# A change to a kernel

A Trainium2 kernel in raw Bass. Each change is traced through the code before it is run; then its result is given, and at the end why.

## The inputs

From the reference program:

~~~python
D_MODEL = 1024
BATCH = 1
SEQ = 256
DEPTH = 2
PLE_DIM = 256
GRID_W = 64
NA_HEADS = 8
NA_HEAD_DIM = 64
NA_ROWS = 8
NA_COLS = 16
NA_BAND = 2 * NA_COLS
NA_NCB = GRID_W // NA_COLS
NA_WIDTH = NA_HEADS * NA_HEAD_DIM
MLA_HEADS = 8
MLA_NOPE = 64
MLA_ROPE = 32
MLA_V = 64
MLA_Q_LORA = 768
MLA_KV_LORA = 256
MLA_WIDTH = MLA_HEADS * MLA_V
ROPE_THETA = 10000.0
Q_BLOCK = 128
N_IN = 3 * NA_WIDTH + MLA_Q_LORA + MLA_KV_LORA + MLA_ROPE + 2 * D_MODEL
D_FF = 2816
N_EXPERTS = 8
TOP_K = 2
D_FF_EXPERT = 3584
N_DENSE = (DEPTH + 1) // 2
N_MOE = DEPTH // 2
DEEPNORM_ALPHA = (2 * DEPTH) ** 0.25
DEEPNORM_BETA = (8 * DEPTH) ** -0.25
LN_EPS = 1e-5
RMS_EPS = 1e-6
MASK_VALUE = -1e30
DEPTH_2 = 1
HEAD_DIM = 64
N_HEADS_A = 4
N_HEADS_C = 4
N_HEADS_D = 4
CONV_CH = 4 * HEAD_DIM
CONV_K = 3
MIX_WIDTH = (N_HEADS_A + N_HEADS_C + N_HEADS_D) * HEAD_DIM + CONV_CH
N_GROUPS = MIX_WIDTH // HEAD_DIM
BLOCK = 128
CMP_LEN = 32
CMP_STRIDE = 16
CMP_HIDDEN = 256
SEL_BLOCK = 64
N_SELECT = 16
def setup_inputs(seed=0):
    out = dict(first_inputs(seed))
    for name, value in second_inputs(seed + 1).items():
        if name != "x":
            out[name + "_2"] = value
    return out
def setup_inputs(seed=0):
    import zlib
    import numpy as np
    out = dict(_drawn_inputs(seed))
    spreads = {}
    factors = {'b_gate': 8.0,
     'q_norm_g': 8.0,
     'w_uq': 2.714,
     'kv_norm_g': 8.0,
     'na_rpb': 8.0,
     'moe_b_router': 3.648,
     'b_gate_2': 8.0,
     'g_q_nsa_2': 8.0,
     'g_k_cmp_2': 8.0,
     'g_k_slc_2': 8.0,
     'g_k_win_2': 8.0,
     'pe_k_cmp_2': 7.783,
     'g_q_dil_2': 8.0,
     'g_k_dil_2': 8.0,
     'g_out_2': 3.729,
     'g_ffn_2': 4.663}
    for name, (base, spread) in spreads.items():
        noise = np.random.default_rng([zlib.crc32(name.encode()), seed]).standard_normal(out[name].shape)
        drawn = base * np.exp(spread * noise) if base else spread * noise
        out[name] = jnp.asarray(drawn.astype(out[name].dtype))
    for name, factor in factors.items():
        out[name] = (out[name] * factor).astype(out[name].dtype)
    return out
~~~

## The kernel

This version passes the check below. Parts that the changes do not touch are left out, as marked.

~~~python
from contextlib import ExitStack
import numpy as np
import concourse.bass as bass
from concourse import mybir
from concourse.alu_op_type import AluOpType as ALU
F32 = mybir.dt.float32
F32R = mybir.dt.float32r
I32 = mybir.dt.int32
U32 = mybir.dt.uint32
ACT = mybir.ActivationFunctionType
AX_X = mybir.AxisListType.X
P = 128
SEQ = 256
QT = SEQ // P
D = 1024
DT = D // P
LAYERS = 2
HD = 64
ALPHA = (2 * LAYERS) ** 0.25
# ... lines 20 to 26 left out
QLT, KVLT = Q_LORA // P, KV_LORA // P
# ... lines 28 to 32 left out
NOPE_TILES, ROPE_TILES = MLA_H * NOPE // P, MLA_H * ROPE // P
LAYER_D = QLT + KVLT + 4 + 1 + NOPE_TILES + 2
# ... lines 35 to 37 left out
FT = FF // P
EXPERTS, FFE = 8, 3584
# ... lines 40 to 58 left out
SLOPES_A, SLOPES_D = SLOPES[0::2], SLOPES[1::2]
SLOTS, SLOT = 7, 4096
# ... lines 61 to 67 left out
        for _ in range(2):
# ... lines 69 to 82 left out
MOE_ORDER = moe_order()
# ... lines 84 to 87 left out
SHORTS = 6
# ... lines 89 to 102 left out
    out, at = {}, 0
# ... lines 104 to 114 left out
def shape_constants():
# ... lines 116 to 157 left out
    put2("dist_cmp", np.where(dc >= 0, dc, far))
    put2("vis_cmp", dc >= 0)
# ... lines 160 to 166 stand in the diff
        def sb(name, shape, dt=F32):
            base_of[name] = -(-nc.sbuf_base // 32) * 32
            return ctx.enter_context(nc.sbuf_tensor(name, shape, dt))
        def parts(name, of, shape, first=0):
            return nc.alloc_sbuf_tensor_at(name, shape, F32R, offset=base_of[of] + 4 * first)
        def sem(name):
            return ctx.enter_context(nc.semaphore(name))
# ... lines 174 to 176 left out
        work = sb("work", [P, DT, SEQ])
# ... lines 178 to 183 left out
        std = sb("std", [P, 2, SEQ])
# ... lines 185 to 198 left out
        def tiles(ap, n):
            return ap.rearrange("p (t s) -> p t s", t=n)
        def const(name):
            return consts[:, slice(*CONST_AT[name])]
        def param(name):
            return params[:, slice(*PARAM_AT[name])]
        ring_lo = [parts(f"weights_rest{i}", "weight_ring", [P, SLOT], SLOT * i) for i in range(SLOTS)]
        q_na, k_na, v_na, v_mla = [tiles(a, n) for a, n in zip(cut(arena_gate, [1024] * 4), (4, 4, QT, QT))]
# ... lines 207 to 212 stand in the diff
        q_nope, q_rope, k_nope, k_rope = cut(arena_mla, [NOPE_TILES * SEQ, ROPE_TILES * SEQ, NOPE_TILES * SEQ, SEQ])
        q_nope, q_rope, k_nope = tiles(q_nope, NOPE_TILES), tiles(q_rope, ROPE_TILES), tiles(k_nope, NOPE_TILES)
        o_na, o_mla = [tiles(a, 4) for a in cut(arena_o, [1024, 1024])]
# ... lines 216 to 224 left out
        ff_w = [parts(f"ffn_weights_short{b}", "arena_gate", [P, 2048], 2048 * (1 - b)) for b in range(2)]
# ... lines 226 to 279 left out
        act_ps = [ctx.enter_context(nc.psum_tensor(f"act_ps{i}", [P, 512], F32)) for i in range(2)]
        dve_ps = [ctx.enter_context(nc.psum_tensor(f"dve_ps{i}", [P, 512], F32)) for i in range(2)]
        job_ps = [ctx.enter_context(nc.psum_tensor(f"job_ps{i}", [P, 512], F32)) for i in range(4)]
        score_ps, turn_ps, out_ps = job_ps[0:2], job_ps[2], job_ps[3]
        acc_ps = job_ps
# ... lines 285 to 293 left out
        dve_tile_ready, dve_tile_done = sem("dve_tile_ready"), sem("dve_tile_done")
        down_used = sem("down_used")
# ... lines 296 to 299 left out
        merged_short, merged_split = sem("merged_short"), sem("merged_split")
        act_w_short, pool_w_short, dve_w_short = sem("act_w_short"), sem("pool_w_short"), sem("dve_w_short")
# ... lines 302 to 312 stand in the diff
        scores_ready, max_ready, exp_done = sem("scores_ready"), sem("max_ready"), sem("exp_done")
        probs_ready, probsT_ready, probsT_copied = sem("probs_ready"), sem("probsT_ready"), sem("probsT_copied")
# ... lines 315 to 323 left out
        last_y, last_scattered, turn_added = [sem(f"last_y{i}") for i in range(2)], sem("last_scattered"), sem("turn_added")
# ... lines 325 to 336 left out
        group_normed, mix_ready, x_mixed = sem("group_normed"), sem("mix_ready"), sem("x_mixed")
        x_mixed_squared = sem("x_mixed_squared")
        out_ready, out_stored = sem("out_ready"), sem("out_stored")
        def panel(w, c0, c1):
            return w[:, c0:c1].rearrange("(k p) n -> p k n", p=P)
        def halves(src):
            k, n = src.shape[1], src.shape[2]
            def dmas(slot):
                dst = slot[:, 0:k * n].rearrange("p (k n) -> p k n", k=k)
                h = k // 2
                return [(dst[:, 0:h, :], src[:, 0:h, :]), (dst[:, h:k, :], src[:, h:k, :])]
            return dmas
# ... lines 349 to 353 left out
        def two_panels(w, c0):
            return pair_block(w, w, c0 // 256, c0 // 256 + 1)
# ... lines 356 to 358 left out
        def ple_block(l):
            def dmas(slot):
                return [(tiles(slot[:, 0:2 * D], 2), panel(t["w_ple"][l], 0, D)),
                        (tiles(slot[:, 2 * D:2 * D + 2 * SEQ], 2),
                         t["p"][l].rearrange("(k p) s -> p k s", p=P))]
            return dmas
        def ffn_plan(w1, w3, w2, f_tiles):
            return [(pair_block(w1, w3, i, i), "AADD") if kind == "pair" else
                    (down_block(w2, i, f_tiles), "W" * (min(4, f_tiles - 4 * i) // 2)) for kind, i in ffn_order(f_tiles)]
# ... lines 368 to 380 left out
        def layer_plan(l):
            w = t["w_in"][l]
            out = [(halves(panel(w, COL_LAT + c0, COL_LAT + c1)), "D" * ((c1 - c0) // P)) for c0, c1 in lat_blocks(l)]
            out += [(two_panels(w, COL_Q), "AAAA"), (two_panels(w, COL_K), "DDDD"), (None, "AA"),
                    (halves(panel(w, COL_ROPE, COL_ROPE + P)), "D"), (two_panels(w, COL_V), "AA"),
                    (halves(panel(t["w_uq"][l], 0, 384)), "AAA"), (halves(panel(t["w_uq"][l], 384, 768)), "AAA"),
# ... lines 387 to 394 stand in the diff
            if not l:
                out += [(None, "AAAA")]
# ... lines 397 to 414 left out
        for i, what in enumerate(("DDAAA", "AA", "AA", "AAAA", "AA", "AA")):
# ... lines 416 to 419 left out
        ffn_first.append(loads_of(plan))
        plan += [(None, "A")] + ffn_plan(t["w_gate_2"], t["w_up_2"], t["w_down_2"], FFT2)
        blocks, n, tiles_before = [], Counts(), []
# ... lines 423 to 434 stand in the diff
            units = []
# ... lines 436 to 442 stand in the diff
            units = []
# ... lines 444 to 449 left out
        def layer_unit_split(l, i):
            if i in POOL_UNITS:
                return pool_w_split, len(POOL_UNITS) * l + POOL_UNITS.index(i) + 1
            return dve_w_split, len(DVE_UNITS) * l + DVE_UNITS.index(i) + 1
# ... lines 454 to 497 left out
        block = ctx.enter_context(nc.Block())
# ... lines 499 to 558 left out
        def _(pool):
# ... lines 560 to 570 left out
            for l in range(LAYERS):
# ... lines 572 to 575 left out
                for i in POOL_UNITS:
                    block, c, _ = units[i]
                    half = slice(c * 2048, (c + 1) * 2048)
                    if i >= 2:
                        pool.wait_ge(*weights_landed(block))
                        pool.wait_ge(*units[i - 2][2])
                        nc.gpsimd.tensor_copy(ff_w[i % 2][:, :], ring[:, block % SLOTS, half]).then_inc(pool_w_short, 1)
# ... lines 583 to 585 left out
                    nc.gpsimd.tensor_tensor(ring_lo[block % SLOTS][:, half], ring[:, block % SLOTS, half], ff_w[i % 2][:, :],
# ... lines 587 to 593 stand in the diff
                for i in range(QT):
                    pool.wait_ge(moe_unit_done, (base + EXPERTS - 1) * UNITS + ROWS_FETCHED[i] - SHORTS)
                    pool.wait_ge(y_stored, 16 * ((EXPERTS - 1) * (turn + 1) + 1))
                    pool.wait_ge(x_rows_turned, base + EXPERTS)
# ... lines 598 to 629 left out
            def step(ins):
                nonlocal steps
                steps += 1
                ins.then_inc(conv_step, 1)
                pool.wait_ge(conv_step, steps)
# ... lines 635 to 648 left out
        def _(pe):
# ... lines 650 to 662 left out
            def dve_bank():
                i = n.d
                n.d += 1
                if i >= 2:
                    pe.wait_ge(dve_tile_done, i - 1)
                return dve_ps[i % 2]
            def product(out, lhs, rhs, first=True, last=True, after=None):
                for k in range(len(lhs)):
                    if after:
                        pe.wait_ge(*after(k))
                    m = nc.tensor.matmul(out, lhs[k], rhs[k], start=first and k == 0, stop=last and k == len(lhs) - 1)
                return m
            def cols(w, c0, c1):
                return [w[:, k, c0:c1] for k in range(w.shape[1])]
            def feature_tiles(what, w, rhs, tile=P, after=None):
                for j in range(w.shape[2] // tile):
                    out = act_bank() if what == "A" else dve_bank()
                    m = product(out[0:tile, 0:SEQ], cols(w, j * tile, (j + 1) * tile), rhs, after=after if j == 0 else None)
                    m.then_inc(act_tile_ready if what == "A" else dve_tile_ready, 1)
            def k_tiles(a, k=DT):
# ... lines 683 to 703 stand in the diff
                            m.then_inc(rows_turned, 1)
            def normed_x(k):
                return lambda i: (x_ready, DT * (k - 1) + i + 1)
            def attention(first, pairs, fill):
                def scores(p):
                    two = jobs[2 * p:2 * p + 2]
                    if p >= 1:
                        pe.wait_ge(exp_done, 2 * p)
                    if two[0]["normed"]:
                        pe.wait_ge(*two[0]["normed"])
# ... lines 714 to 737 left out
                def values(p):
                    two = jobs[2 * p:2 * p + 2]
# ... lines 740 to 745 left out
                            m = nc.tensor.matmul(out_ps[j["at"], p % 2 * SEQ:(p % 2 + 1) * SEQ], j["v"][i], probsT[0:ks, b, i, :],
                                                 start=i == 0, stop=i == tiles_k - 1)
# ... lines 748 to 758 left out
            def split_product(out, w, at, x_parts, after=None):
                short, rest = w
                for k in range(DT):
                    if after:
                        pe.wait_ge(*after(k))
                    for i, (a, x_part) in enumerate(((short, 0), (short, 1), (rest, 0))):
# ... lines 765 to 778 stand in the diff
                    block, c, _ = layer_units(l)[i]
                    pe.wait_ge(*layer_unit_split(l, i))
                    short, rest = tiles(ff_w[i % 2][:, :], 4), tiles(ring_lo[block % SLOTS][:, c * 2048:(c + 1) * 2048], 4)
                    if c == 0:
                        banks = [act_bank(), act_bank()]
                    for r, bank in enumerate(banks):
                        for k in range(4):
                            if i < 6 and r == 0:
                                pe.wait_ge(*after(4 * c + k))
# ... lines 788 to 802 left out
                            m = nc.tensor.transpose(bank[:, k * P:(k + 1) * P], x[:, 4 * half + k, i * P:(i + 1) * P], const("ident"))
                        m.then_inc(act_tile_ready, 1)
            def swiglu(f_tiles, after, by_rows=False):
                units = ffn_units(f_tiles, n)
                for u, (kind, block, c, pair, _) in enumerate(units):
                    pe.wait_ge(ffn_w_split, n.unit + u + 1)
                    half = slice(c * 2048, (c + 1) * 2048)
                    short, rest = ff_w[u % 2][:, :], ring_lo[block % SLOTS][:, half]
                    if kind == "w2":
                        pe.wait_ge(ffn_h_ready, n.pair + pair + 1)
                        short, rest = tiles(short, 2), tiles(rest, 2)
# ... lines 814 to 904 left out
                            m = nc.tensor.transpose(job_ps[0][0:CAP, i * P:(i + 1) * P], pick_gate[:, i, :], const("ident"))
# ... lines 906 to 938 left out
            for l in range(LAYERS):
                xs = k_tiles(x)
                for i, (c0, c1) in enumerate(lat_blocks(l)):
                    feature_tiles("D", weights(DT, c1 - c0, landed=l + i > 0), xs,
                                  after=None if i else normed_x(2 * l) if l else first_pieces)
# ... lines 944 to 958 left out
                norm_sum(const("ones"), k_tiles(z, QLT))
# ... lines 960 to 976 left out
                    feature_tiles("A", weights(QLT, 384), k_tiles(lat, QLT))
# ... lines 978 to 985 left out
                nc.tensor.matmul(dve_bank()[:, 0:SEQ], const("turn"), k_unturned, start=True, stop=True)\
                    .then_inc(dve_tile_ready, 1)
                heads_w = []
                def heads_tiles(o, j0, j1):
                    for j in range(j0, j1):
                        product(dve_bank()[:, 0:SEQ], cols(heads_w[-1], j * P, (j + 1) * P), k_tiles(o, 4)).then_inc(dve_tile_ready, 1)
                def beside_pair(p):
                    if p < layer_pairs:
                        if p % 2 == 0:
                            heads_w.append(weights(DT, 512))
                        for j in (2 * p, 2 * p + 1):
                            product(act_bank()[:, 0:SEQ], cols(heads_w[-1], j % 4 * P, (j % 4 + 1) * P), xs).then_inc(act_tile_ready, 1)
# ... lines 998 to 1002 left out
                heads_tiles(o_na, 2, DT)
# ... lines 1004 to 1011 stand in the diff
                def embedding(j0, j1):
                    for j in range(j0, j1):
# ... lines 1014 to 1033 stand in the diff
                        pe.wait_ge(sel_ready, 1)
                        bank = dve_bank()
                        nc.tensor.matmul(bank[:, 0:8], const("before"), sel[:, 0, 0:EXPERTS], start=True, stop=True)
                        product(bank[:, 8:16], [const("ones"), const("before")], [sel[:, i, 0:EXPERTS] for i in range(QT)])
                        product(bank[:, 16:24], [const("ones")] * QT, [sel[:, i, 0:EXPERTS] for i in range(QT)])\
                            .then_inc(dve_tile_ready, 1)
                    ple_rows(l, lambda k: (ffn_x_split, DT * l + k + 1), places)
                    pe.wait_ge(overflow_ready, 1)
                    more = pe.value_load(overflow[0:1, 0:1], min_val=0, max_val=1)
                    experts(0)
# ... lines 1044 to 1050 stand in the diff
                c0 = sum(COL2[other][1] for other in IN2_ORDER[i][:IN2_ORDER[i].index(name)])
                return [w[:, k, c0:c0 + COL2[name][1]] for k in range(DT)]
            def two_tiles(bank, lhs, ready, after=None):
                for j in range(2):
                    m = product(bank[:, j * SEQ:(j + 1) * SEQ], [a[:, j * P:(j + 1) * P] for a in lhs], zs, after=None if j else after)
                m.then_inc(ready, 1)
# ... lines 1057 to 1061 left out
            def head_mean_of(squares, count, ready=None):
                bank = act_bank()
                if ready:
                    pe.wait_ge(*ready)
# ... lines 1066 to 1083 left out
            def stick_scores():
                pe.wait_ge(act_tile_done, conv_inputs - 3)
                for pair in range(2):
                    banks = [dve_bank(), dve_bank()]
# ... lines 1088 to 1201 left out
        def _(act):
            n = Counts()
            def ready():
                i = n.a
                n.a += 1
                act.wait_ge(act_tile_ready, i + 1)
                return act_ps[i % 2]
# ... lines 1209 to 1211 left out
            def square(out, src, done, width=None):
                nc.scalar.activation(out, src, ACT.Square).then_inc(done, 1)
            def logs_and_exps():
                nc.scalar.preload_act_table_set("natural_log_exp_and_others")
            def inverse_root_of_sum(two, scale, eps, done):
# ... lines 1217 to 1245 stand in the diff
                def exp(a):
                    j = jobs[a]
# ... lines 1248 to 1251 left out
                    for i in range(QT):
                        src = (score_ps[a % 2][:, i * SEQ:(i + 1) * SEQ] if j["kind"] == "mla"
# ... lines 1254 to 1349 left out
            d_tiles = 0
            for l in range(LAYERS):
# ... lines 1352 to 1368 left out
                def gate_tiles(p):
                    for s in (2 * p, 2 * p + 1):
                        read(gates[s // DT][:, s % DT, :], ACT.Identity, bias=param("b_gate")[:, l * 16 + s:l * 16 + s + 1])
                attention(layer_pairs * l, layer_pairs, gate_tiles)
# ... lines 1373 to 1378 stand in the diff
                    act.wait_ge(*weights_landed(block))
                    nc.scalar.activation(ff_w[i % 2][:, :], ring[:, block % SLOTS, c * 2048:(c + 1) * 2048], ACT.Copy)\
                        .then_inc(act_w_short, 1)
# ... lines 1382 to 1393 stand in the diff
                    for j in range(4):
# ... lines 1395 to 1400 left out
                    d_tiles = d_ln + FT
                else:
# ... lines 1403 to 1408 left out
                    nc.scalar.activation(z_rows, x_tok, ACT.Copy, scale=ALPHA).then_inc(rows_scaled, 1)
                    for j in range(4):
# ... lines 1411 to 1414 left out
                        if j == 3:
                            act.wait_ge(*layer_units(l)[6][2])
# ... lines 1417 to 1426 left out
                    with act.If(more > 0):
# ... lines 1428 to 1440 stand in the diff
            def rooted(a, done):
                act.wait_ge(act_tile_done, n.a)
                nc.scalar.activation(a, a, ACT.Exp, scale=-0.5).then_inc(done, 1)
# ... lines 1444 to 1448 left out
            act.wait_ge(dve_tile_ready, d_tiles + 1)
            square(flat(sq_q), dve_ps[d_tiles % 2][:, :], head_squares_ready)
            act.wait_ge(dve_tile_ready, d_tiles + 2)
# ... lines 1452 to 1461 left out
            def stick_logs(pair):
# ... lines 1463 to 1465 left out
                part = slice(4 * pair, 4 * pair + 4)
# ... lines 1467 to 1471 left out
            def stick_exp(pair):
                act.wait_ge(dve_tile_done, d_stick + 6 + 2 * pair)
                part = slice(4 * pair, 4 * pair + 4)
# ... lines 1475 to 1540 left out
        def _(dve):
            n = Counts()
            V = nc.vector
            def ready():
                i = n.d
                n.d += 1
                dve.wait_ge(dve_tile_ready, i + 1)
                return dve_ps[i % 2]
            def step(ins):
                n.step += 1
                ins.then_inc(dve_step, 1)
# ... lines 1552 to 1592 stand in the diff
                    V.tensor_copy(ff_x[0][:, j, :], x[:, j, :]).then_inc(ffn_x_short, 1)
                if j >= 1:
                    dve.wait_ge(ffn_x_short, DT * l + j)
                    V.tensor_tensor(ff_x[1][:, j - 1, :], x[:, j - 1, :], ff_x[0][:, j - 1, :], ALU.subtract)\
                        .then_inc(ffn_x_split, 1)
# ... lines 1598 to 1601 left out
            def attention(first, pairs, between=None, fill=None):
                def maxima(a):
# ... lines 1604 to 1609 left out
                    if j["kind"] == "far":
                        if a == LAYERS * layer_jobs:
                            dve.wait_ge(const2_loaded, 32)
                        step(V.scalar_tensor_tensor(probs[:, b, :, 0:ks], j["bias"], -j["slope"],
                                                    tiles(bank[:, :], QT)[:, :, 0:ks], ALU.mult, ALU.add))
                        src = probs[:, b, :, 0:ks]
                    else:
                        src = tiles(bank[:, :], QT)
# ... lines 1618 to 1671 left out
            def act_tiles(k):
                a_tiles[0] += k
                dve.wait_ge(act_tile_done, a_tiles[0])
# ... lines 1675 to 1685 left out
            def split_layer_w(l, i):
                units = layer_units(l)
                block, c, _ = units[i]
                dve.wait_ge(*weights_landed(block))
                dve.wait_ge(*units[i - 2][2])
                half = slice(c * 2048, (c + 1) * 2048)
                V.tensor_copy(ff_w[i % 2][:, :], ring[:, block % SLOTS, half]).then_inc(dve_w_short, 1)
                dve.wait_ge(dve_w_short, layer_unit_split(l, i)[1])
                V.tensor_tensor(ring_lo[block % SLOTS][:, half], ring[:, block % SLOTS, half], ff_w[i % 2][:, :], ALU.subtract)\
                    .then_inc(dve_w_split, 1)
# ... lines 1696 to 1830 left out
            for l in range(LAYERS):
# ... lines 1832 to 1885 left out
                def merged_first(j):
                    dve.wait_ge(dve_tile_done, merged_at + j + 1)
                    V.tensor_copy(merged_parts[0][:, j, :], merged[:, j, :]).then_inc(merged_short, 1)
                def merged_rest(j):
                    dve.wait_ge(merged_short, DT * l + j + 1)
                    V.tensor_tensor(merged_parts[1][:, j, :], merged[:, j, :], merged_parts[0][:, j, :], ALU.subtract)\
                        .then_inc(merged_split, 1)
                for j in range(DT):
                    step(V.tensor_tensor(tmp[:, j % 2, :], ready()[:, 0:SEQ], gates[1][:, j, :], ALU.mult))
                    V.tensor_tensor(merged[:, j, :], merged[:, j, :], tmp[:, j % 2, :], ALU.add).then_inc(dve_tile_done, 1)
# ... lines 1896 to 1898 left out
                        merged_rest(j - 2)
# ... lines 1900 to 1912 stand in the diff
                    step(V.reciprocal(route[:, 4:6], route[:, 4:6]))
                    step(V.tensor_tensor(route[:, 6:8], route[:, 4:6], route[:, 2:4], ALU.mult))
                    expert_of, by_k = route[:, 8:12].rearrange("p (t n) -> p n t", n=2), lambda a: tiles(a, 2)
# ... lines 1916 to 1921 left out
                def embedded_gated(b):
                    i, half = b % 2, slice(b // 2 * 512, (b // 2 + 1) * 512)
                    step(V.tensor_tensor(embedded[i][:, half], embedded[i][:, half], ple_gates[l][:, i, half], ALU.mult))
                    return V.tensor_tensor(z_rows[:, i, half], z_rows[:, i, half], embedded[i][:, half], ALU.add)
                if l == 0:
# ... lines 1927 to 1944 stand in the diff
                    dve.wait_ge(rows_scaled, 1)
                    for b in range(4):
                        act_tiles(1)
# ... lines 1948 to 1955 left out
                else:
# ... lines 1957 to 1959 left out
                    with dve.If(more > 0):
                        for turn in range(1, PASSES):
                            dve.wait_ge(y_summed, QT * turn)
                            for b in range(4):
                                dve.wait_ge(last_scattered, 4 * (turn - 1) + b + 1)
                                V.tensor_tensor(z[:, 2 * b:2 * b + 2, :], z[:, 2 * b:2 * b + 2, :], tiles(acc_ps[b][:, :], 2),
                                                ALU.add).then_inc(turn_added, 1)
                            dve.wait_ge(turn_added, 4 * turn)
                            V.tensor_scalar(last_place, last_place, -float(CAP), None, ALU.add).then_inc(place_moved, 1)
                            dve.wait_ge(place_moved, turn)
                            experts(turn)
# ... lines 1971 to 1983 stand in the diff
            V.tensor_scalar(g_q8[:, 0:1], param("g_q_nsa"), HD ** -0.5, None, ALU.mult)
            step(V.tensor_scalar(g_q8[:, 1:2], param("g_q_dil"), HD ** -0.5, None, ALU.mult))
# ... lines 1986 to 1992 left out
            by_gain(qa, tiles(bank[:, :], 2), g_q8[:, 0:1], sq_q).then_inc(dve_tile_done, 1)
            bank = ready()
            dve.wait_ge(head_roots_ready, 2)
            by_gain(kk[:, 0, :], bank[:, 0:SEQ], param("g_k_direct"), sq_kk).then_inc(dve_tile_done, 1)
# ... lines 1997 to 1999 left out
            def windows():
                dve.wait_ge(cmp_swapped, 32)
                for of_v, win, pe_name in ((0, win_k, "pe_k"), (1, win_v, "pe_v")):
                    for half, r in enumerate((lower, upper)):
                        src = cmp_in[:, (half + of_v) % 2, :]
# ... lines 2005 to 2009 left out
            def stick_soft_of(pair):
                dve.wait_ge(stick_log, pair + 1)
                part = slice(4 * pair, 4 * pair + 4)
# ... lines 2013 to 2146 left out
~~~

## The check

Each version is built for the chip and then run in the instruction-level simulator with its race detector on. The run must end, and the outputs must be finite and agree with the reference within bounds. A version can fail by a data race, a semaphore race, a deadlock, NaN or inf, wrong values, a read of memory that it has not written, or a refusal by the build. The simulator fills memory that was never written with NaN and refuses most reads of bytes that still belong to an earlier tile.

## Change 1, to the kernel above

~~~diff
--- before.py
+++ after.py
@@ -160,7 +160,7 @@
     return c, c2
 class Counts:
     def __init__(self):
-        self.a = self.d = self.w = self.m = self.block = self.unit = self.pair = self.step = self.norm = 0
+        self.a = self.d = self.w = self.m = self.u = self.block = self.unit = self.pair = self.step = 0
 def build(nc, t):
     with ExitStack() as ctx:
         base_of = {}
@@ -207,6 +207,7 @@
         ple_gates = [tiles(arena_mla[:, 2048 * l:2048 * (l + 1)], QT) for l in range(LAYERS)]
         embedded = [a[:, :, :, :].rearrange("p b t s -> p (b t s)") for a in (probs, probsT)]
         z_rows = z[:, :, :].rearrange("p t s -> p (t s)").rearrange("p (t d) -> p t d", t=QT)
+        alpha_ident = std[:, 0, 0:P]
         row_stats, row_mean, row_log, row_root = cut(tmp[:, 1, 0:32], [24, 4, 2, 2])
         merged_parts = [parts("merged_short", "arena_mla", [P, DT, SEQ]), parts("merged_rest", "arena_mla", [P, DT, SEQ], 2048)]
         gates = [work, z]
@@ -302,11 +303,11 @@
         pool_w_split, dve_w_split = sem("pool_w_split"), sem("dve_w_split")
         ffn_h_short, ffn_h_ready = sem("ffn_h_short"), sem("ffn_h_ready")
         act_step, dve_step = sem("act_step"), sem("dve_step")
-        norm_root_ready, lat_root_ready = sem("norm_root_ready"), sem("lat_root_ready")
+        lat_root_ready = sem("lat_root_ready")
         rows_normed, rows_turned, row_spread, row_logs, row_roots = (
-            sem("rows_normed"), sem("rows_turned"), sem("row_spread"), sem("row_logs"), sem("row_roots"))
+            [sem(f"rows_normed{i}") for i in range(QT)], sem("rows_turned"), sem("row_spread"), sem("row_logs"), sem("row_roots"))
         acc_ready, ple_unit_used, rows_scaled = sem("acc_ready"), sem("ple_unit_used"), sem("rows_scaled")
-        centred, squares_ready, scaled, x_ready = sem("centred"), sem("squares_ready"), sem("scaled"), sem("x_ready")
+        merged_unit_used, alpha_ready, x_ready = sem("merged_unit_used"), sem("alpha_ready"), sem("x_ready")
         z_ready, latents_ready, rms_ready, x_squared = sem("z_ready"), sem("latents_ready"), sem("rms_ready"), sem("x_squared")
         head_squares_ready, head_roots_ready, group_squared, group_roots_ready = (
             sem("head_squares_ready"), sem("head_roots_ready"), sem("group_squared"), sem("group_roots_ready"))
@@ -387,8 +388,8 @@
                     (halves(panel(t["w_ukv"][l], 0, 1024)), "D" * NOPE_TILES + "DAA"), (None, "D")]
             out += [(halves(panel(w, COL_GATE + 512 * i, COL_GATE + 512 * (i + 1))), "AAAA") for i in range(4)]
             out += [(halves(panel(t["w_na_o"][l], 0, D)), "D" * DT), (halves(panel(t["w_mla_o"][l], 0, D)), "D" * DT)]
-            out += [(two_panels(t["w_out"][l], 512 * i), "DDDD") for i in range(2)]
-            out += [(None, "D"), (ple_block(l), "A" * 5)]
+            out += [(halves(panel(t["w_out"][l], 512 * i, 512 * (i + 1))), "UU") for i in range(2)]
+            out += [(ple_block(l), "AAAA")]
             if l:
                 out += [(None, "D" + "A" * 4)]
             out += [(halves(panel(t["w_ple_gate"][l], 512 * i, 512 * (i + 1))), "AA") for i in range(2)]
@@ -423,12 +424,12 @@
         for at, (dmas, what) in enumerate(plan):
             if dmas:
                 tiles_before.append((n.a, n.d))
-            n.a, n.d, n.w, n.m = [at + what.count(kind) for at, kind in zip((n.a, n.d, n.w, n.m), "ADWM")]
+            n.a, n.d, n.w, n.m, n.u = [at + what.count(kind) for at, kind in zip((n.a, n.d, n.w, n.m, n.u), "ADWMU")]
             if at == router_at:
                 x_tok_at = n.a
             if dmas:
                 blocks.append((dmas, {"A": (act_tile_ready, n.a), "D": (dve_tile_ready, n.d),
-                                      "W": (down_used, n.w), "M": (mix_ready, n.m)}[what[-1]]))
+                                      "W": (down_used, n.w), "M": (mix_ready, n.m), "U": (merged_unit_used, n.u)}[what[-1]]))
         total = n
         conv_inputs = tiles_before[first_in2 + len(IN2_ORDER)][0]
         def layer_units(l):
@@ -436,7 +437,7 @@
             for i in range(8):
                 block, c = ple_block_at[l] + (i // 2 - 2 if i < 4 else i // 2 - 1), i % 2
                 a, d = tiles_before[block]
-                units.append((block, c, (dve_tile_ready, d + 2 * (c + 1)) if i < 4 else
+                units.append((block, c, (merged_unit_used, 4 * l + i + 1) if i < 4 else
                               (act_tile_ready, a + 2) if c else (ple_unit_used, 2 * l + i // 2 - 1)))
             return units
         def in_units(l):
@@ -587,7 +588,7 @@
                                             ALU.subtract).then_inc(pool_w_split, 1)
                 if l < LAYERS - 1:
                     mask_bias(l + 1)
-                    pool.wait_ge(dve_tile_done, LAYER_D + 3 * DT)
+                    pool.wait_ge(merged_unit_used, 4)
                     nc.gpsimd.memset(clear_rows, 0.0).then_inc(rows_clear, 1)
             def experts(turn):
                 base = EXPERTS * turn
@@ -683,21 +684,13 @@
                 return [a[:, i, :] for i in range(k)]
             def token_tiles(a, i, k=DT):
                 return [a[:, j, i * P:(i + 1) * P] for j in range(k)]
-            def last_tiles(count):
-                base = n.d - count
-                return lambda k: (dve_tile_done, base + k + 1)
             def norm_sum(matrix, src, after=None):
                 product(act_bank()[:, 0:SEQ], [matrix] * len(src), src, after=after).then_inc(act_tile_ready, 1)
-            def layer_norm(l, after, fill=None):
-                product(dve_bank()[:, 0:SEQ], [const("ones")] * DT, k_tiles(z), after=after).then_inc(dve_tile_ready, 1)
-                if fill:
-                    fill()
-                norm_sum(const("ones"), k_tiles(work), lambda i: (squares_ready, 4 * l + i // 2 + 1))
-            def turn_rows(l, banks):
+            def turn_rows(norm, banks):
                 for i in range(QT):
                     for j in range(DT):
                         if j % 4 == 0:
-                            pe.wait_ge(rows_normed, 4 * l + 2 * i + j // 4 + 1)
+                            pe.wait_ge(rows_normed[i], 2 * norm + j // 4 + 1)
                         m = nc.tensor.transpose(banks[j // 2][:, j % 2 * SEQ + i * P:j % 2 * SEQ + (i + 1) * P],
                                                 z_rows[:, i, j * P:(j + 1) * P], const("ident"))
                         if i == QT - 1 and j % 2:
@@ -765,14 +758,27 @@
                         m = nc.tensor.matmul(out, a[:, k, at], x_parts[x_part][:, k, :], start=(k == i == 0),
                                              stop=(k == DT - 1 and i == 2))
                 return m
-            def merged_tiles(l, after):
-                for i in range(4):
-                    block, c, _ = layer_units(l)[i]
-                    pe.wait_ge(*layer_unit_split(l, i))
-                    w = tiles(ff_w[i % 2][:, :], DT), tiles(ring_lo[block % SLOTS][:, c * 2048:(c + 1) * 2048], DT)
-                    for j in range(2):
-                        split_product(dve_bank()[:, 0:SEQ], w, slice(j * P, (j + 1) * P), merged_parts,
-                                      after if i == j == 0 else None).then_inc(dve_tile_ready, 1)
+            def residual_rows(l):
+                pe.wait_ge(alpha_ready, l + 1)
+                for b in range(4):
+                    for j in range(4):
+                        nc.tensor.matmul(acc_ps[b][:, j * P:(j + 1) * P], x[:, b % 2 * 4 + j, b // 2 * P:(b // 2 + 1) * P],
+                                         alpha_ident, start=j == 0, stop=False, skip_group_check=True)
+            def merged_rows(l, after):
+                for u in range(4):
+                    block, c, _ = layer_units(l)[u]
+                    pe.wait_ge(*layer_unit_split(l, u))
+                    short, rest = tiles(ff_w[u % 2][:, :], 4), tiles(ring_lo[block % SLOTS][:, c * 2048:(c + 1) * 2048], 4)
+                    for i in range(QT):
+                        for k in range(4):
+                            if u < 2 and i == 0:
+                                pe.wait_ge(*after(4 * c + k))
+                            for p, (a, w) in enumerate(((0, short), (1, short), (0, rest))):
+                                m = nc.tensor.matmul(acc_ps[2 * i + u // 2][:, :], merged_parts[a][:, 4 * c + k, i * P:(i + 1) * P], w[:, k, :],
+                                                     start=False, stop=(c == 1 and k == 3 and p == 2), skip_group_check=True)
+                        if u == 3 and i == 0:
+                            m.then_inc(acc_ready, 1)
+                    m.then_inc(merged_unit_used, 1)
                 n.block += 2
             def ple_rows(l, after, beside=None):
                 for i in range(4, 8):
@@ -1004,8 +1010,8 @@
                 heads_w.append(weights(4, D))
                 pe.wait_ge(out_copied, layer_pairs * (l + 1))
                 heads_tiles(o_mla, 0, DT)
-                merged_tiles(l, lambda k: (merged_split, DT * l + k + 1))
-                after = last_tiles(DT)
+                residual_rows(l)
+                merged_rows(l, lambda k: (merged_split, DT * l + k + 1))
                 i = n.block
                 w_ple = weights(2, D)
                 p_l = tiles(ring[:, i % SLOTS, 2 * D:2 * D + 2 * SEQ], 2)
@@ -1014,20 +1020,22 @@
                         half = slice(j // 2 * 512, (j // 2 + 1) * 512)
                         product(act_bank()[:, :], token_tiles(p_l, j % 2, 2), [w_ple[:, k, half] for k in range(2)])\
                             .then_inc(act_tile_ready, 1)
-                layer_norm(l, after, lambda: embedding(0, 1))
-                embedding(1, 4)
+                embedding(0, 2)
+                pe.wait_ge(dve_tile_done, n.d)
+                turn_rows(2 * l, dve_ps + job_ps[0:2])
+                embedding(2, 4)
                 if l == 0:
                     ple_rows(l, lambda k: (ffn_x_split, k + 1))
                     turn_x(l)
                     swiglu(FT, None, by_rows=True)
                     pe.wait_ge(act_tile_done, n.a)
-                    turn_rows(l, act_ps + job_ps[0:2])
+                    turn_rows(2 * l + 1, act_ps + job_ps[0:2])
                 else:
+                    pe.wait_ge(x_ready, DT * (2 * l + 1))
                     bank = dve_bank()
                     for i in range(QT):
                         m = product(bank[:, 8 * i:8 * i + 8], token_tiles(x, i),
-                                    [param("router_w")[:, 8 * k:8 * k + 8] for k in range(DT)],
-                                    after=normed_x(2 * l + 1) if i == 0 else None)
+                                    [param("router_w")[:, 8 * k:8 * k + 8] for k in range(DT)])
                     m.then_inc(dve_tile_ready, 1)
                     turn_x(l)
                     def places():
@@ -1044,7 +1052,7 @@
                     with pe.If(more > 0):
                         for turn in range(1, PASSES):
                             experts(turn)
-                    turn_rows(l, dve_ps + job_ps[0:2])
+                    turn_rows(2 * l + 1, dve_ps + job_ps[0:2])
             norm_sum(const("ones"), k_tiles(work), lambda k: (x_squared, k + 1))
             zs = k_tiles(z)
             def in2_cols(w, i, name):
@@ -1217,29 +1225,19 @@
                 read(two[:, 0, :], ACT.Ln, bias=const(eps), scale=scale)
                 act.wait_ge(act_tile_done, n.a)
                 nc.scalar.activation(two[:, 1, :], two[:, 0, :], ACT.Exp, scale=-0.5).then_inc(done, 1)
-            def layer_norm(l, last_centred, beside, after_root):
-                logs_and_exps()
-                for b in range(4):
-                    if b < 3:
-                        act.wait_ge(centred, 3 * l + b + 1)
-                    else:
-                        act.wait_ge(dve_tile_done, last_centred)
-                    square(work[:, 2 * b:2 * b + 2, :], z[:, 2 * b:2 * b + 2, :], squares_ready)
-                inverse_root_of_sum(std, 1.0 / D, "ln_eps", norm_root_ready)
-                after_root()
-                for j in range(DT):
-                    act.wait_ge(scaled, DT * l + j + 1)
-                    shift = param("ln1_b")[:, l * DT + j:l * DT + j + 1]
-                    nc.scalar.activation(x[:, j, :], z[:, j, :], ACT.Identity, bias=shift).then_inc(x_ready, 1)
-                    beside(j)
-            def rows_root(l):
-                logs_and_exps()
+            def rows_root(norm):
                 for i in range(QT):
-                    act.wait_ge(row_spread, QT * l + i + 1)
+                    act.wait_ge(row_spread, QT * norm + i + 1)
                     nc.scalar.activation(row_log[:, i:i + 1], row_mean[:, 2 * i + 1:2 * i + 2], ACT.Ln, bias=const("ln_eps"))\
                         .then_inc(row_logs, 1)
-                    act.wait_ge(row_logs, QT * l + i + 1)
+                    act.wait_ge(row_logs, QT * norm + i + 1)
                     nc.scalar.activation(row_root[:, i:i + 1], row_log[:, i:i + 1], ACT.Exp, scale=-0.5).then_inc(row_roots, 1)
+            def normed_x(l, which, j, banks):
+                if j % 2 == 0:
+                    act.wait_ge(rows_turned, 4 * (2 * l + which - 1) + j // 2 + 1)
+                at = slice(l * DT + j, l * DT + j + 1)
+                nc.scalar.activation(x[:, j, :], banks[j // 2][:, j % 2 * SEQ:(j % 2 + 1) * SEQ], ACT.Identity,
+                                     bias=param(f"ln{which}_b")[:, at], scale=param(f"ln{which}_g")[:, at]).then_inc(x_ready, 1)
             def inverse_root(out, **kw):
                 read(out, ACT.Ln, bias=const("rms_eps")[kw.get("rows", slice(0, P)), :], **kw)
             def attention(first, pairs, fill):
@@ -1373,6 +1371,7 @@
                 act.wait_ge(act_tile_done, n.a)
                 for g in gates:
                     nc.scalar.activation(g[:, :, :], g[:, :, :], ACT.Sigmoid).then_inc(merge_gates_ready, 1)
+                nc.scalar.activation(alpha_ident, const("ident"), ACT.Copy, scale=ALPHA).then_inc(alpha_ready, 1)
                 units = layer_units(l)
                 def short_w(i):
                     block, c, _ = units[i]
@@ -1382,12 +1381,18 @@
                 act.wait_ge(pv_ready, layer_pairs * (l + 1))
                 for i in range(2):
                     short_w(i)
-                d_ln = d_tiles + LAYER_D + 3 * DT + 1
+                d_ln = d_tiles + LAYER_D + 2 * DT
                 def embedding(*js):
                     for j in js:
                         read(embedded[j % 2][:, j // 2 * 512:(j // 2 + 1) * 512], ACT.Copy, width=512)
-                embedding(0)
-                layer_norm(l, d_ln, lambda j: embedding(*{1: (2,), 4: (3,)}.get(j, ())), lambda: embedding(1))
+                logs_and_exps()
+                rows_root(2 * l)
+                embedding(0, 1)
+                for j in range(DT):
+                    normed_x(l, 1, j, dve_ps + job_ps[0:2])
+                    if j == 5:
+                        embedding(2)
+                embedding(3)
                 def gate_rows(j):
                     read(ple_gates[l][:, j % 2, j // 2 * 512:(j // 2 + 1) * 512], ACT.Sigmoid, width=512)
                 if l == 0:
@@ -1428,13 +1433,11 @@
                         for turn in range(1, PASSES):
                             experts(turn)
                     d_tiles = d_ln + 2
-                rows_root(l)
+                logs_and_exps()
+                rows_root(2 * l + 1)
                 for j in range(DT):
                     if l == 0:
-                        if j % 2 == 0:
-                            act.wait_ge(rows_turned, j // 2 + 1)
-                        nc.scalar.activation(x[:, j, :], (act_ps + job_ps[0:2])[j // 2][:, j % 2 * SEQ:(j % 2 + 1) * SEQ], ACT.Identity,
-                                             bias=param("ln2_b")[:, j:j + 1], scale=param("ln2_g")[:, j:j + 1]).then_inc(x_ready, 1)
+                        normed_x(l, 2, j, act_ps + job_ps[0:2])
                     else:
                         act.wait_ge(x_ready, DT * (2 * LAYERS - 1) + j + 1)
                         square(work[:, j, :], x[:, j, :], x_squared)
@@ -1552,41 +1555,41 @@
                 dve.wait_ge(dve_step, n.step)
             def copy(out, rows=slice(0, P), width=SEQ):
                 V.tensor_copy(out, ready()[rows, 0:width]).then_inc(dve_tile_done, 1)
-            def per_tile(a, count):
-                return a.unsqueeze(1).to_broadcast([P, count, SEQ])
-            def layer_norm(l):
-                bank = ready()
+            def row_part(b):
+                return z_rows[:, b // 2, b % 2 * 512:(b % 2 + 1) * 512]
+            def row_spread_of(b, src):
+                m = V.bn_stats(row_stats[:, 6 * b:6 * b + 6], src)
+                if b % 2:
+                    step(m)
+                    V.bn_aggr(row_mean[:, b - 1:b + 1], row_stats[:, 6 * b - 6:6 * b + 6]).then_inc(row_spread, 1)
+            def rows_normalised(norm, i, src):
+                dve.wait_ge(row_roots, QT * norm + i + 1)
+                for b in (2 * i, 2 * i + 1):
+                    V.tensor_scalar(row_part(b), src(b), row_mean[:, 2 * i:2 * i + 1], row_root[:, i:i + 1], ALU.subtract, ALU.mult)\
+                        .then_inc(rows_normed[i], 1)
+            def second_norm(l, summed):
                 for b in range(4):
-                    two = z[:, 2 * b:2 * b + 2, :]
-                    V.scalar_tensor_tensor(two, per_tile(bank[:, 0:SEQ], 2), -1.0 / D, two, ALU.mult, ALU.add)\
-                        .then_inc(dve_tile_done if b == 3 else centred, 1)
-                act_tiles(2)
-                dve.wait_ge(norm_root_ready, l + 1)
-                for j in range(DT):
-                    i = l * DT + j
-                    V.scalar_tensor_tensor(z[:, j, :], z[:, j, :], param("ln1_g")[:, i:i + 1], std[:, 1, :], ALU.mult, ALU.mult)\
-                        .then_inc(scaled, 1)
-                    if j >= 2:
-                        split_x(l, j - 2)
-                split_x(l, DT - 2)
-                split_x(l, DT - 1)
-                split_x(l, DT)
-            def rows_norm(l, summed):
+                    dve.wait_ge(*summed(b))
+                    V.tensor_tensor(row_part(b), row_part(b), acc_ps[b][:, :], ALU.add).then_inc(z_ready, 1)
+                    dve.wait_ge(z_ready, 4 * l + b + 1)
+                    row_spread_of(b, row_part(b))
                 for i in range(QT):
-                    for b in (2 * i, 2 * i + 1):
-                        dve.wait_ge(*summed(b))
-                        part = z_rows[:, i, b % 2 * 512:(b % 2 + 1) * 512]
-                        V.tensor_tensor(part, part, acc_ps[b][:, :], ALU.add).then_inc(z_ready, 1)
-                    for b in (2 * i, 2 * i + 1):
-                        dve.wait_ge(z_ready, 4 * l + b + 1)
-                        m = V.bn_stats(row_stats[:, 6 * b:6 * b + 6], z_rows[:, i, b % 2 * 512:(b % 2 + 1) * 512])
-                    step(m)
-                    V.bn_aggr(row_mean[:, 2 * i:2 * i + 2], row_stats[:, 12 * i:12 * i + 12]).then_inc(row_spread, 1)
-                    dve.wait_ge(row_roots, QT * l + i + 1)
-                    for b in (2 * i, 2 * i + 1):
-                        part = z_rows[:, i, b % 2 * 512:(b % 2 + 1) * 512]
-                        V.tensor_scalar(part, part, row_mean[:, 2 * i:2 * i + 1], row_root[:, i:i + 1], ALU.subtract, ALU.mult)\
-                            .then_inc(rows_normed, 1)
+                    rows_normalised(2 * l + 1, i, row_part)
+            def first_norm(l):
+                def bank(b):
+                    return acc_ps[b][:, :]
+                dve.wait_ge(merged_unit_used, 4 * l + 2)
+                row_spread_of(0, bank(0))
+                row_spread_of(2, bank(2))
+                split_layer_w(l, 4)
+                dve.wait_ge(acc_ready, 4 * l + 1)
+                row_spread_of(1, bank(1))
+                rows_normalised(2 * l, 0, bank)
+                dve.wait_ge(merged_unit_used, 4 * l + 4)
+                row_spread_of(3, bank(3))
+                rows_normalised(2 * l, 1, bank)
+                for j in range(DT + 1):
+                    split_x(l, j)
             def split_x(l, j):
                 if j < DT:
                     dve.wait_ge(x_ready, 2 * DT * l + j + 1)
@@ -1900,13 +1903,9 @@
                 merged_first(DT - 1)
                 merged_rest(DT - 2)
                 merged_rest(DT - 1)
-                for j in range(DT):
-                    V.scalar_tensor_tensor(z[:, j, :], x[:, j, :], ALPHA, ready()[:, 0:SEQ], ALU.mult, ALU.add)\
-                        .then_inc(dve_tile_done, 1)
-                    if j in (1, 3, 5):
-                        split_layer_w(l, 2 + j // 2)
-                dve.wait_ge(dve_tile_done, n.d)
-                layer_norm(l)
+                split_layer_w(l, 2)
+                split_layer_w(l, 3)
+                first_norm(l)
                 def token_gates():
                     dve.wait_ge(exp_gap, 1)
                     step(V.tensor_scalar(route[:, 4:6], route[:, 2:4], 1.0, None, ALU.add))
@@ -1927,18 +1926,18 @@
                     for i in (6, 7):
                         split_layer_w(l, i)
                     at = counts(ffn_first[0])
-                    at.a += 3 + 4 + 4
+                    at.a += 4 + 4 + 4
                     units = ffn_units(FT, at)
                     dve.wait_ge(*layer_units(l)[6][2])
                     split_w(units, 0)
                     dve.wait_ge(*layer_units(l)[7][2])
                     split_w(units, 1)
-                    act_tiles(3 + 4 + 4)
+                    act_tiles(4 + 4 + 4)
                     for b in range(4):
                         m = embedded_gated(b)
                     step(m)
                 else:
-                    act_tiles(3)
+                    act_tiles(4)
                     router()
                     split_layer_w(l, 6)
                     split_layer_w(l, 7)
@@ -1971,13 +1970,13 @@
                         dve.wait_ge(last_scattered, 4 * PASSES)
                         dve.wait_ge(y_summed, QT * PASSES)
                 if l == 0:
-                    rows_norm(l, lambda b: (acc_ready, b + 1) if b < 3 else (down_used, n.w))
+                    second_norm(l, lambda b: (acc_ready, b + 2) if b < 3 else (down_used, n.w))
                 else:
                     dve.wait_ge(y_summed, QT)
-                    rows_norm(l, lambda b: (last_scattered, b + 1))
+                    second_norm(l, lambda b: (last_scattered, b + 1))
             for j in range(DT):
                 if j % 2 == 0:
-                    dve.wait_ge(rows_turned, 4 * (LAYERS - 1) + j // 2 + 1)
+                    dve.wait_ge(rows_turned, 4 * (2 * LAYERS - 1) + j // 2 + 1)
                 at = slice((LAYERS - 1) * DT + j, (LAYERS - 1) * DT + j + 1)
                 V.tensor_scalar(x[:, j, :], (dve_ps + job_ps[0:2])[j // 2][:, j % 2 * SEQ:(j % 2 + 1) * SEQ], param("ln2_g")[:, at],
                                 param("ln2_b")[:, at], ALU.mult, ALU.add).then_inc(x_ready, 1)
~~~

### Trace

1. The hunks in order:
- `Counts` gains `u` and loses `norm`.
- `alpha_ident = std[:, 0, 0:P]` is a new view.
- Semaphores: `rows_normed` becomes two. `merged_unit_used` and `alpha_ready` are new. `norm_root_ready`, `centred`, `squares_ready` and `scaled` go.
- Plan: w_out blocks use `halves(...)` with "UU". The norm "D" goes, and ple "A"*5 becomes "AAAA". `units` 0 to 3 release on `merged_unit_used`.
- Pool: the `clear_rows` wait changes.
- PE: `turn_rows(norm, banks)`, `residual_rows` and `merged_rows` use `acc_ps`, followed by turns into `dve_ps + job_ps[0:2]`.
- ACT: `rows_root(norm)`, `normed_x`, the alpha write, and `d_ln`.
- DVE: `first_norm`, `second_norm`, and tile counts 3 to 4.

2. Weight layout. Does unit (block, c) hold what `merged_rows` indexes? `halves` stores `[P, 8, 512]` as 4096 columns. c=0 is therefore k 0..3 and c=1 is k 4..7, and `tiles(..., 4)` gives `[P, 4, 512]`. Unit 0 is columns 0..511 with k 0..3. Unit 3 is columns 512..1023 with k 4..7. The output bank `2 * i + u // 2` runs 0, 2 for u=0 and u=1, then 1, 3 for u=2 and u=3. Each output is 512 fp32, exactly one bank. The operand `merged_parts[a][:, 4 * c + k, tokens]` matches the weight's k.

3. Residual. For b=2, `x[:, 0 + j, 128:256]` against `alpha_ident` gives rows of tokens 128..255 and features 128j onward, in `acc_ps[2]`. That agrees with i=1, half 0. Could `start=j == 0` harm the bank? Per the Trainium skill's PSUM page, the first start clears the bits of the whole bank. j=1..3 then overwrite their own columns, and later matmuls without start add. Each bank gets one start, so all 512 columns are seeded and then accumulated. `stop` changes none of this.

4. Who holds `job_ps` when PE seeds it? Bank 3 is `out_ps`, covered by `pe.wait_ge(out_copied, layer_pairs * (l + 1))`. The score and turn banks are read on the way to those outputs, so the same wait follows those reads.

5. `alpha_ident` bytes. Its writer is ACT, `then_inc(alpha_ready, 1)`, and PE waits `l + 1`. Other printed users of `std` went with the layer norm. The latent norm's use is earlier in the layer, and its rows feed attention before ACT reaches this line. At l=1 the latent write to `std` follows layer 0's turned rows, hence PE's reads. The remaining latent lines are left out.

6. Split weights. `split_layer_w(l, 2)` waits for `units[0][2]` = `merged_unit_used` 4l+1. PE unit 0 needs `alpha_ready` and `merged_split` up to 4, which DVE issued earlier. Unit 3 waits 4l+2. Unit 4 waits 4l+3, and PE unit 2 needs only the already issued split 2. No cycle. Before, DVE split 2, 3, 4 in that order, and that order is kept. Ring releases for "UU" are 2, 4, 6, 8, matching four increments a layer.

7. Can DVE read a bank PE is still writing? `merged_unit_used` ≥ 4l+2 means u=1 is complete, so banks 0 and 2 are final while PE writes 1 and 3. Bank 1 is read after `acc_ready` ≥ 4l+1, attached at u=3, i=0 to that bank's last matmul. By then PE is on bank 3. Bank 3 waits for 4l+4. A collision of the kind the skill's PSUM page warns about does not arise.

8. `acc_ready` totals. Layer 0 gives 1 here, and the FFN's banks 0..2 give 2, 3, 4, which `(acc_ready, b + 2)` waits for. Layer 1 waits for 5. The FFN lines that increment it are left out, but the former waits 1, 2, 3 with `down_used` for the last imply three increments.

9. Statistics. b=0 and b=2 write columns 0:6 and 12:18. b=1 writes 6:12, steps, and aggregates 0:12 into `row_mean[:, 0:2]`. b=3 aggregates 12:24 into 2:4. Is the unstepped b=0 result visible? The stepped b=1 stands between, and DVE's wait for its increment covers the earlier b=0 too. `row_spread` rises i=0 then i=1, as ACT's `QT * norm + i + 1` expects, for norms 0..3.
`tmp[:, 1]` was last read by the merge's DVE add, which DVE has waited for on `dve_tile_done` in `merged_first(DT - 1)`. ACT's writes there follow `row_spread`.

10. `rows_normalised` writes `z_rows`, which is `gates[1]`. The gates' last reader is DVE's own merge, already past. Scalars are SBUF `[P,1]` and the single tensor is in PSUM: legal. A 512-wide `bn_stats` input is the same width as before.

11. Turning. `turn_rows` puts j=0..3 into `dve_ps`, free by `pe.wait_ge(dve_tile_done, n.d)`. j=4..7 go to `job_ps[0:2]`, which are `acc_ps[0:2]`, still a source for row block 0. Does PE overwrite them early? At j=4, i=0 it waits `rows_normed[0]` ≥ 2·norm+2, so both reads of banks 0 and 1 are complete. Banks 2 and 3 are not targets. For i=1 the matching semaphore orders `z_rows[:, 1]`.

12. `rows_turned` rises by 4 per norm. ACT bases are 0 (l0 first), 4 (l0 second) and 8 (l1 first), and the last DVE base is 4·3=12. ACT reads bank j//2 only after its last transpose, while PE is on later banks.

13. Reuse of `dve_ps` after ACT's reads. `dve_bank` only waits on `dve_tile_done`, which ACT's x reads do not raise. Layer 0: `ple_rows` waits `ffn_x_split`, reaching 8, which needs `x_ready` 8. Layer 1: `pe.wait_ge(x_ready, DT * (2 * l + 1))` is 24 = 16+8. Both close it before the next D tile. `acc_ps[2:4]` come back into use after the same points.

14. ACT and PE order. ACT takes `rows_root`, tiles 0 and 1, x 0..5, tile 2, x 6..7, tile 3. PE issues tiles 0 and 1 before the turn. Tile 2 needs tile 0 read, and ACT reads tiles 0 and 1 before needing `rows_turned`. DVE's root wait for i=0 needs only `row_spread` for i=0. No circle.

15. Counts. D per layer was 19+24+1=44 and is now 19+16=35, which is `d_ln`. Then FT=22 or 2 more follow. A drops 5 to 4. DVE formerly took 2 then 3, now 4, and `at.a` is 4+4+4. The new count is followed by `dve_ps[d_tiles % 2]`.

16. Pool's `clear_rows` waits `merged_unit_used` 4, meaning PE has finished with `merged_parts` and DVE with `merged`. The view's placement is left out. It cannot be `work`, which the old layer norm wrote after the old wait. Whether any left-out line uses `per_tile` or `n.norm`, or how `router_at` is set, cannot be seen.

17. Weighing. No printed line gives a fault. The riskiest new access is PE's transpose into `job_ps[0:2]` while they hold `acc_ps[0:2]`, closed by `pe.wait_ge(rows_normed[i], 2 * norm + j // 4 + 1)`. The ACT read of `dve_ps` is closed by the `x_ready` and `ffn_x_split` waits. The forecast is a pass, with doubt left for the unprinted aliases.

Verdict before the run: it passes the check (chance of passing: 83 in 100).

### Result

The version passed the check. It also gave the right result on a Trainium2 chip.

## Why change 1 passed

A near version failed with a data race:

~~~text
PsumBankConflict: PSUM bank conflict (core 0): DVE READ(dve_ps0) and the earlier PE WRITE(dve_ps0) both use PSUM bank 2, partitions 0-31, and nothing orders them: the earlier instruction is PE instruction #7689 and engine DVE is only synchronized with PE instructions through #7687.
Prior Instruction I-7578 :  PE Matmult out=[dt.float32@dve_ps0_set+256:[[512, 128], [1, 128]]] in=[dt.float32@consts_sb_set:[[1499, 128], [1, 128]], dt.float32@pre_norm_set+128:[[2048, 128], [1, 128]]] start_tensor_calc=True stop_tensor_calc=True is_transpose=True tile_size=(128, 128) tile_position=(0, 0) 
[cut]
~~~

From that version to this one:

~~~diff
--- before.py
+++ after.py
@@ -1977,5 +1977,5 @@
             for j in range(DT):
                 if j % 2 == 0:
-                    dve.wait_ge(rows_turned, 4 * (LAYERS - 1) + j // 2 + 1)
+                    dve.wait_ge(rows_turned, 4 * (2 * LAYERS - 1) + j // 2 + 1)
                 at = slice((LAYERS - 1) * DT + j, (LAYERS - 1) * DT + j + 1)
                 V.tensor_scalar(x[:, j, :], (dve_ps + job_ps[0:2])[j // 2][:, j % 2 * SEQ:(j % 2 + 1) * SEQ], param("ln2_g")[:, at],
~~~

`turn_rows` now runs four times instead of twice, and each run adds 4 to `rows_turned`. The totals after the runs are 4, 8, 12 and 16. The final DVE loop reads the fourth turn, so it must wait for 13, 14, 15 and 16. `4 * (2 * LAYERS - 1) + j // 2 + 1` gives exactly these.

The near version kept `4 * (LAYERS - 1) + j // 2 + 1`, which is 5 to 8. Those values are already reached when layer 0's second turn ends, so the wait orders nothing in the last norm.

The message shows the result. DVE reads `dve_ps0` while PE instruction #7689 is unordered with it, and DVE is synchronised with PE only through #7687. I-7578 is a transpose to `dve_ps0_set+256` from `pre_norm_set+128`, which fits `i = 0`, `j = 1` of `turn_rows`. The DVE read is likely the `j = 0` read of `dve_ps[0]`.

The rule is in the code: a wait on a running count must include every earlier increment. The message confirms it. The skill's PSUM page adds that two engines on one bank and quadrant collide even at different columns. No chip run of the near version is shown.

The trace in hindsight. The forecast was right. Step 12 decided it: bases 0, 4 and 8 for ACT and "the last DVE base is 4·3=12", so the waits are 13 to 16. That is the value the near version lacked, although step 17 ranked another access as riskiest.

Recounted: `LAYER_D` is 19, the D tiles fall from 44 to 35, and layer 0's `acc_ready` ends at 4.

Steps 4, 5 and 8 rest partly on left-out lines. Step 16's "It cannot be `work`" is an inference from the old order, not a printed placement. The pass settles these doubts, and those about `per_tile`, `n.norm` and `router_at`, for this build.

To carry over. When a change adds runs of a routine that raises a shared, never-reset semaphore, recompute the base of every wait on it, on each engine and including waits after the loop. A base left too low may already be met, and then it orders nothing new.
